# A change to a kernel

A Trainium2 kernel in Tile. Each change is traced through the code before it is run; then its result is given, and at the end why.

## The inputs

From the reference program:

~~~python
D_MODEL = 1024
BATCH = 1
SEQ = 256
DEPTH = 4
N_MIXERS = 3
N_A = (DEPTH + 2) // 3
N_B = (DEPTH + 1) // 3
N_C = DEPTH // 3
EPS = 1e-6
GM_CHUNK = 128
GM_GROUPS = 8
GM_INNER = 2 * D_MODEL
GM_GROUP_DIM = GM_INNER // GM_GROUPS
MLA_HEADS = 8
MLA_Q_RANK = D_MODEL // 4
MLA_KV_RANK = D_MODEL // 8
MLA_NOPE = 128
MLA_ROPE = 64
MLA_V = 128
ROPE_THETA = 10000.0
ATTN_BLOCK = 128
HG_HEADS = 8
HG_DK = 128
HG_DV = D_MODEL // HG_HEADS
HG_CHUNK = 64
FF_DIM = 2816
CONV_W = 3
kernel_name = 'hybrid_gmlp_mla_hgrn2_convffn_adaln'
~~~

The reference program's inputs, by name, type and shape:

~~~text
x: float32 [1, 256, 1024]
c: float32 [1, 1024]
positions: int32 [1, 256]
ada_w: float32 [4, 1024, 6144]
ada_b: float32 [4, 6144]
mix_norm_g: float32 [4, 1024]
ffn_norm_g: float32 [4, 1024]
gm_w_in: float32 [2, 1024, 4096]
gm_ln_g: float32 [2, 2048]
gm_ln_b: float32 [2, 2048]
gm_w_s: float32 [2, 8, 128, 128]
gm_b_s: float32 [2, 8, 128]
gm_w_out: float32 [2, 2048, 1024]
mla_w_a: float32 [1, 1024, 448]
mla_q_norm_g: float32 [1, 256]
mla_kv_norm_g: float32 [1, 128]
mla_w_qb: float32 [1, 256, 1536]
mla_w_kvb: float32 [1, 128, 2048]
mla_w_o: float32 [1, 1024, 1024]
hg_lb: float32 [4, 1024]
hg_w_in: float32 [1, 1024, 4096]
hg_norm_g: float32 [1, 128]
hg_w_o: float32 [1, 1024, 1024]
ff_w_up: float32 [4, 1024, 5632]
ff_conv_w: float32 [4, 3, 5632]
ff_conv_b: float32 [4, 5632]
ff_w_down: float32 [4, 2816, 1024]
final_g: float32 [1024]
~~~

## The kernel

This version passes the check below. Parts that the changes do not touch are left out, as marked.

~~~python
import contextlib
import math
from contextlib import ExitStack
import numpy as np
import concourse.bass as bass
from concourse import mybir
F32 = mybir.dt.float32
F32R = mybir.dt.float32r
I32 = mybir.dt.int32
U8 = mybir.dt.uint8
AF = mybir.ActivationFunctionType
ALU = mybir.AluOpType
AX = mybir.AxisListType
PSUM = bass.MemoryType.PSUM
D = 1024
S = 256
L = 4
P = 128
KC = D // P
EPS = 1e-6
NF = 22
GI = 2048
NRAW = 5
GAPS = [3, 0, 5, 4, 7, 3, 4, 0]
GAPW = 7
GAPBIG = 4
LAST = 2
GCH = 6
KOUT = 1
VVAT = (1, 1)
ESACT = 1
OUTS = ((0, 0, 4), (0, 4, 4), (1, 0, 4), (1, 4, 4))
CONVAT = (3,)
SQACT = [3, 7]
WARM = 12
FIRST = "a0 d v0 a1 a2 d v1 a3 v2 a4 d v3 a5 v4 a6 d v5 a7 v6 p v7"
DMA_AHEAD = 1
LAG = 2
OLAG = 1
ROPE = 1
MLA_ADA = 6
HGF = 2
HGO = "o0 o1 s0 a0 o2 s1 a1 n0 o3 s2 n1 w0 s3 n2 w1 n3 w2 w3"
ENDLAG = 1
STLAG = 3
ADA_P = [(0, 5), (1, 2), (1, 3), (2, 4), (2, 5), (3, 1), (3, 3), (3, 4), (3, 5)]
ADA_D = [(0, 2), (0, 3), (0, 4), (1, 0), (1, 1), (1, 4), (1, 5), (2, 0), (2, 1), (2, 2), (2, 3), (3, 0), (3, 2)]
RATE = {("mix", 0): (0.05, 0.4), ("u", 0): (0.1, 0.9), ("go", 0): (0.35, 0.7), ("up", 0): (0.05, 0.05),
        ("dn", 0): (0.0, 0.8), ("mix", 1): (1.85, 0.6), ("up", 1): (0.05, 0.2), ("dn", 1): (0.0, 0.85),
        ("mix", 2): (0.05, 0.4), ("lev", 2): (0.9, 0.25), ("hout", 2): (0.25, 1.05), ("up", 2): (0.0, 0.15),
        ("dn", 2): (0.1, 1.0), ("mix", 3): (0.1, 1.6), ("u", 3): (0.05, 1.5), ("go", 3): (0.2, 1.25),
        ("up", 3): (0.35, 0.0), ("dn", 3): (0.0, 0.7)}
MAGIC = 12582912.0
TWO_PI = 2.0 * math.pi
_COLS = {}
_n = 0
for _name, _w in (("mix_g", 32), ("ada_b", 192), ("ffn_g", 32), ("final_g", 8), ("qg", 2), ("kvg", 1),
                  ("gmlb", 32), ("lb", 32), ("hgn", 1)):
    _COLS[_name] = _n
    _n += _w
NPRM = _n
def col(name, i=0):
    return _COLS[name] + i
def consts():
    c = {}
    sel = np.zeros((P, 4), np.float32)
    sel[np.arange(4) * 32, np.arange(4)] = 1.0
    c["sel"] = sel
    c["ident"] = np.eye(P, dtype=np.float32)
    p = np.arange(P) % 32
    t = np.arange(32)
    m = np.zeros((P, 6, 32), np.int32)
    m[:, 0] = p[:, None] == t[None, :]
    for i, s in enumerate((1, 2, 4, 8, 16)):
        same = (p[:, None] // (2 * s)) == (t[None, :] // (2 * s))
        m[:, 1 + i] = same & ((p[:, None] // s) % 2 == 0) & ((t[None, :] // s) % 2 == 1)
    c["gmask"] = m
    inv = (10000.0 ** (-np.arange(0, 64, 2) / 64.0)).astype(np.float32)
    r = np.arange(P)
    c["freq"] = np.stack([inv[r % 32], np.where(r % 64 < 32, -1.0, 1.0).astype(np.float32)], 1).astype(np.float32)
    return c
def build(ctx, tc, A, out, stages=None):
# ... lines 83 to 86 left out
    one = ctx.enter_context(tc.tile_pool(name="one", bufs=1))
    wp = ctx.enter_context(tc.tile_pool(name="wp", bufs=1))
    tp = ctx.enter_context(tc.tile_pool(name="tp", bufs=1))
    pp = ctx.enter_context(tc.tile_pool(name="pp", bufs=1, space=PSUM))
    def big(name, shape=(P, 2048), dt=F32):
        return tp.tile(list(shape), dt, tag="big", name=name, bufs=10)
    def t1(name, w=256, dt=F32):
        return tp.tile([P, w], dt, tag="t1", name=name, bufs=6)
    def t2(name, shape=(P, 512), dt=F32):
        return tp.tile(list(shape), dt, tag="t2", name=name, bufs=3)
    def sm(name, w, dt=F32):
        return tp.tile([P, w], dt, tag="sm", name=name, bufs=6)
    def acc(name, shape=(P, 512)):
        return pp.tile(list(shape), F32, tag="acc", name=name, bufs=4)
    def misc(name, shape=(P, 512)):
        return pp.tile(list(shape), F32, tag="misc", name=name, bufs=3)
    x = one.tile([P, KC, S], F32, name="x")
    prm = one.tile([P, NPRM], F32, name="prm")
    for i in range(2):
        nc.sync.dma_start(x[:, 4 * i : 4 * i + 4, :], A["x"][:, 4 * i : 4 * i + 4, :])
    cin = one.tile([P, 8], F32, name="cin")
    nc.scalar.dma_start(cin[:], A["c"])
    n0, n1 = _COLS["ada_b"] + 48, _COLS["lb"]
    nc.scalar.dma_start(prm[:, :n0], A["prm"][:, :n0])
    sel = one.tile([P, 4], F32, name="sel")
    nc.scalar.dma_start(sel[:], A["sel"])
    ident = one.tile([P, P], F32, name="ident")
    gmask = one.tile([P, 6, 32], U8, name="gmask")
    freq = one.tile([P, 2], F32, name="freq")
    def late_consts():
        with tc.issue_after(state["lastdma"]):
            nc.sync.dma_start(prm[:, n1:], A["prm"][:, n1:])
            nc.sync.dma_start(ident[:], A["ident"])
            nc.sync.dma_start(freq[:], A["freq"])
            gm32 = t1("gm32", 192, I32)
            nc.sync.dma_start(gm32[:], A["gmask"].rearrange("p a b -> p (a b)"))
        dve.tensor_copy(gmask[:], gm32[:].rearrange("p (a b) -> p a b", a=6))
    onesw = one.tile([P, P], F32, name="ones")
    pool.memset(onesw[:], 1.0)
    ones = onesw[:, 0:32]
    epsc = one.tile([P, 1], F32, name="epsc")
    pool.memset(epsc[:], EPS)
    cact = one.tile([P, 8], F32, name="cact")
    act.activation(cact[:], cin[:], AF.Silu)
    def crep(kc):
        return cact[:, kc : kc + 1].broadcast_to([P, 32])
    plan = []
    def want(aps):
        plan.extend(aps)
    state = {"dma": 0, "conv": 0, "use": 0, "ahead": 2, "chain": (), "left": 99, "tag": "raw", "p": 0.0, "d": 0.0, "gap": 0, "rate": {"p": 0.0, "d": 0.0}}
    raws = []
    ready = []
    halves = []
    def dma_next():
        ap, n = plan[state["dma"]]
        raw = wp.tile([P, 2048], F32, tag="raw", name=f"raw{state['dma']}", bufs=NRAW)
        state["dma"] += 1
        if state["dma"] == 1:
            nc.sync.dma_start(raw[:, :1024], ap[:, :1024])
            raw_, ap = raw[:, 1024:], ap[:, 1024:]
        else:
            raw_ = raw[:, :n]
        i = nc.sync.dma_start(raw_, ap)
        state["lastdma"] = getattr(i, "ins", i)
        raws.append((raw, n))
    def conv_half():
        if not halves:
            if state["dma"] == state["conv"]:
                if state["dma"] == len(plan):
                    return
                dma_next()
            raw, n = raws.pop(0)
            ready.append([])
            halves.extend((raw, o, min(1024, n - o), state["conv"]) for o in range(0, n, 1024))
            state["conv"] += 1
        raw, o, w, n = halves.pop(0)
        wh = wp.tile([P, 1024], F32R, tag="wh", name=f"wh{n}_{o}", bufs=5)
        wl = wp.tile([P, 1024], F32R, tag="wl", name=f"wl{n}_{o}", bufs=5)
        with contextlib.ExitStack() as es:
            for ins in state["chain"]:
                es.enter_context(tc.issue_after(ins))
            act.copy(wh[:, :w], raw[:, o : o + w])
            i = dve.tensor_tensor(wl[:, :w], raw[:, o : o + w], wh[:, :w].bitcast(F32), op=ALU.subtract)
            state["sub"] = getattr(i, "ins", i)
        ready[-1].append((wh, wl))
    def unit(ahead=None, more=DMA_AHEAD):
        u = state["use"]
        ahead = state["ahead"] if ahead is None else ahead
        while state["dma"] < min(len(plan), u + ahead + (more if u else 0)):
            dma_next()
        while state["conv"] < min(len(plan), u + ahead) or halves:
            conv_half()
        state["use"] += 1
        r = ready.pop(0)
        pacing()
        return r
    def pace(kind, l, left=None, tag=None):
        state["rate"] = dict(zip("pd", RATE[kind, l]))
        state["gap"] = GAPS[2 * l + (kind in ("up", "dn"))]
        if left is not None:
            state["left"] = left
        if tag is not None:
            state["tag"] = tag
    def hl(parts, o, n):
        i, r = divmod(o, 1024)
        return parts[i][0][:, r : r + n], parts[i][1][:, r : r + n]
    def mm3(ps, lh, ll, rh, rl, start, stop):
        pe.matmul(ps, lh, rh, start=start, stop=False)
        pe.matmul(ps, lh, rl, start=False, stop=False)
        i = pe.matmul(ps, ll, rh, start=False, stop=stop)
        state["mm"] = getattr(i, "ins", i)
        return i
    mod = one.tile([P, L, 48], F32, name="mod")
    amul = one.tile([P, L, 2, 8], F32, name="amul")
    gate = one.tile([P, L, 2, 8], F32, name="gate")
    def mod_post(l, b0, n):
        part, c = divmod(b0, 8)
        m = mod[:, l, b0 : b0 + n]
        if part in (1, 4):
            name = "mix_g" if part == 1 else "ffn_g"
            g = prm[:, col(name, l * 8 + c) : col(name, l * 8 + c) + n]
            dve.scalar_tensor_tensor(amul[:, l, part // 4, c : c + n], m, 1.0, g, op0=ALU.add, op1=ALU.mult)
        elif part in (2, 5):
            dve.tensor_scalar_add(gate[:, l, part // 5, c : c + n], m, 1.0)
    def mod_store(l, b0, n, ps):
        tr = t1("adat", 32 * n)
        dve.transpose(tr[:], ps)
        c0 = col("ada_b", l * 48 + b0)
        dve.tensor_tensor(mod[:, l, b0 : b0 + n], tr[:].rearrange("p (b i) -> p b i", i=32)[:, :, 0], prm[:, c0 : c0 + n], op=ALU.add)
        mod_post(l, b0, n)
    late = []
    pend = [None, None]
    adaps = pp.tile([P, 2, 256], F32, tag="ada", name="adaps", bufs=1)
    def ada_tile(name, shape):
        if state["tag"] == "big":
            return big(name, shape)
        return wp.tile(list(shape), F32, tag="raw", name=name, bufs=NRAW)
    def ada_tensor(l, u):
        def load(i):
            raw = ada_tile(f"adaw{l}_{u}_{i}", (P, 2, 4, 256))
            nc.sync.dma_start(raw[:].rearrange("p a b c -> p (a b c)"), A["adap"][ADA_P.index((l, u)), i])
            def run():
                h = ADA_P.index((l, u)) % 2
                ps = adaps[:, h, :]
                if i == 0 and pend[h] in late:
                    late.remove(pend[h])
                    pend[h][1]()
                for k in range(2):
                    kc = 2 * i + k
                    for j in range(4):
                        pe.matmul(ps[32 * j : 32 * j + 32, :], crep(kc), raw[:, k, j, :], start=kc == 0, stop=kc == KC - 1,
                                  tile_position=(0, 32 * j))
                if i == 3:
                    pend[h] = (state["use"], lambda: mod_store(l, 8 * u, 8, ps), (l, u))
                    late.append(pend[h])
            return run
        return [lambda i=i: load(i) for i in range(4)]
    def ada_vector(l, u):
        cur_ = {}
        def load(g, half):
            raw = ada_tile(f"adaw{l}_{u}_{g}{half}", (P, 4, 512))
            nc.sync.dma_start(raw[:].rearrange("p a b -> p (a b)"), A["adad"][ADA_D.index((l, u)), g, half])
            def run():
                if half == 0:
                    cur_[g] = tp.tile([P, 512], F32, tag="aacc", name=f"aacc{l}_{u}{g}", bufs=1)
                t = cur_[g]
                for k in range(4):
                    kc = 4 * half + k
                    if kc == 0:
                        dve.tensor_scalar_mul(t[:], raw[:, k, :], cact[:, kc : kc + 1])
                    else:
                        dve.scalar_tensor_tensor(t[:], raw[:, k, :], cact[:, kc : kc + 1], t[:], op0=ALU.mult, op1=ALU.add)
                def end():
                    ps = misc(f"adv{l}_{u}{g}", (P, P))
                    with tc.issue_after(state["mm"]):
                        for j in range(4):
                            pe.matmul(ps[32 * j : 32 * j + 32, :], ones, t[:, P * j : P * j + P], start=True, stop=True,
                                      tile_position=(0, 32 * j))
                    mod_store(l, 8 * u + 4 * g, 4, ps[:])
                if half == 1:
                    late.append((state["use"] + ENDLAG, end, (l, u)))
            return run
        return [lambda g=g, h=h: load(g, h) for g in range(2) for h in range(2)]
    firsts = {}
    def ada_first(l, c):
        raw = wp.tile([P, KC, 4, 64], F32, tag="raw", name=f"adaf{c}", bufs=NRAW)
        nc.sync.dma_start(raw[:].rearrange("p a b c -> p (a b c)"), A["ada0"][l, c])
        ps = misc(f"adaf{c}", (P, 64))
        with contextlib.ExitStack() as es:
            if "pe" in firsts:
                es.enter_context(tc.issue_after(firsts["pe"]))
            for kc in range(KC):
                for j in range(4):
                    i = pe.matmul(ps[32 * j : 32 * j + 32, :], crep(kc), raw[:, kc, j, :], start=kc == 0, stop=kc == KC - 1,
                                  tile_position=(0, 32 * j))
            firsts["pe"] = getattr(i, "ins", i)
        firsts[c] = ps
    def first_store(l, c):
        tr = t1(f"adaft{c}", 64)
        dve.transpose(tr[:], firsts[c][:])
        for e in range(2):
            b = 8 * e + c
            dve.tensor_tensor(mod[:, l, b : b + 1], tr[:, 32 * e : 32 * e + 1], prm[:, col("ada_b", l * 48 + b) : col("ada_b", l * 48 + b) + 1],
                              op=ALU.add)
        mod_post(l, 8 + c, 1)
    todo = {"p": [], "d": []}
    loaded = {"p": [], "d": []}
    owner = {"p": [], "d": []}
    def ada_load(m):
        if todo[m]:
            loaded[m].append((state["use"], todo[m].pop(0)(), state["tag"] == "big"))
    def ada_run(m):
        if not loaded[m]:
            ada_load(m)
        if loaded[m]:
            loaded[m].pop(0)[1]()
            owner[m].pop(0)
    def flush(upto=None, mid=0):
        for e in list(late):
            if e[0] - mid < state["use"] if upto is None else e[2] <= upto:
                late.remove(e)
                e[1]()
    def need(l, u):
        for m in "pd":
            while owner[m] and min(owner[m]) <= (l, u):
                ada_run(m)
        flush((l, u))
    def pacing():
# ... lines 315 to 317 left out
        for m in "pd":
            while loaded[m] and loaded[m][0][0] + 2 <= state["use"] and not (m == "p" and left <= GAPW):
                ada_run(m)
        for m in "pd":
# ... lines 322 to 326 left out
        if left <= GAPW and len(loaded["p"]) < state["gap"]:
            tag, state["tag"] = state["tag"], "big" if sum(e[2] for e in loaded["p"]) < GAPBIG else "raw"
            ada_load("p")
            state["tag"] = tag
    def stat_add(ps, sq, first, last):
        for j in range(4):
            pe.matmul(ps[32 * j : 32 * j + 32, :64], ones, sq[:, 64 * j : 64 * j + 64], start=first, stop=last,
                      tile_position=(0, 32 * j))
    def stat_new(name):
        return misc(name, (P, 64))
    def rms_bc(ps, n, name, pieces=1):
        sd = sm(f"sd{name}", 64)
        i0 = act.activation(sd[:], ps[:], AF.Sqrt, bias=epsc[:], scale=1.0 / n)
        rs = sm(f"rs{name}", 64)
        i1 = dve.reciprocal(rs[:], sd[:])
        state["chain"] = (getattr(i0, "ins", i0), getattr(i1, "ins", i1))
        bc = [misc(f"bc{name}", (P, S // pieces)) for i in range(pieces)]
        for j in range(4):
            i, o = divmod(64 * j, S // pieces)
            pe.matmul(bc[i][:, o : o + 64], sel[:, j : j + 1].broadcast_to([P, P]), rs[:], start=True, stop=True)
        return bc[0] if pieces == 1 else bc
    cur = {"sq": []}
    def square_chunk(c):
# ... lines 350 to 356 left out
        if c == 0:
            act.activation(sm("warm", 1)[:], sq[:, 0:1], AF.Sqrt)
        cur["sq"].append((sq, c))
        while len(cur["sq"]) > (STLAG if c < KC - 1 else 0):
            sq, i = cur["sq"].pop(0)
            stat_add(cur["st"], sq, i == 0, i == KC - 1)
    hh = one.tile([P, KC, S], F32R, name="hh")
    hlo = one.tile([P, KC, S], F32R, name="hlo")
    def modulate_chunk(l, which, c, bc):
        b = 24 * which + c
        sh = mod[:, l, b : b + 1]
        t = t1("nt")
        dve.scalar_tensor_tensor(t[:], x[:, c, :], amul[:, l, which, c : c + 1], bc, op0=ALU.mult, op1=ALU.mult)
        act.activation(hh[:, c, :], t[:], AF.Identity, bias=sh)
        dve.scalar_tensor_tensor(hlo[:, c, :], t[:], sh, hh[:, c, :].bitcast(F32), op0=ALU.add, op1=ALU.subtract)
    def modulated(l, which):
        bc = rms_bc(cur["st"], D, f"n{l}{which}")
        while loaded["p"]:
            ada_run("p")
        need(l, 1 + 3 * which)
        for c in range(KC):
            modulate_chunk(l, which, c, bc[:])
            if c in CONVAT:
                conv_half()
    def residual(l, which, c, ps):
        need(l, 2 + 3 * which)
        dve.scalar_tensor_tensor(x[:, c, :], ps, gate[:, l, which, c : c + 1], x[:, c, :], op0=ALU.mult, op1=ALU.add)
        square_chunk(c)
    def split(h, lo, src):
        act.copy(h, src)
        dve.tensor_tensor(lo, src, h.bitcast(F32), op=ALU.subtract)
    def pair(name, apart):
        if apart:
            return [acc(f"{name}a", (P, S))[:], misc(f"{name}b", (P, S))[:]]
        t = acc(name, (P, 2, S))
        return [t[:, 0, :], t[:, 1, :]]
    def hilo(name, n):
        t = [[], []]
        for i in range((n + 7) // 8):
            for e in range(2):
                t[e].append(big(f"{name}{'hl'[e]}{i}", (P, 8, S), F32R))
        def view(e):
            def at_(c, w=1):
                v = t[e][c // 8]
                return v[:, c % 8, :] if w == 1 else v[:, c % 8 : c % 8 + w, :]
            return at_
        return view(0), view(1)
    def proj_pair(src_h, src_l, nk, name, outer=False):
        w = unit()
        ps = acc(name, (P, 2, S))
# ... lines 407 to 419 left out
    def proj_tok(blocks, name, sink, b0=0):
        for b in range(b0, blocks):
            ps = [acc(f"{name}{b}{t}") for t in range(2)]
            for half in range(2):
                w = unit()
                for k in range(4):
                    kc = half * 4 + k
                    a, bl = hl(w, k * 512, 512)
                    for t in range(2):
                        mm3(ps[t][:], hh[:, kc, t * P : t * P + P], hlo[:, kc, t * P : t * P + P], a, bl, kc == 0, kc == KC - 1)
                    if k == 1:
                        flush(mid=1)
            for t in range(2):
                sink(b, t, ps[t])
    def proj_tok_first(name, sink, start=None):
        ps = [acc(f"{name}{i}") for i in range(4)]
        def chunk(kc):
            if kc % 2 == 0:
                firsts["w"] = unit(1, 0) if start else unit(2)
            with contextlib.ExitStack() as es:
                if start and kc < KC - 1:
                    es.enter_context(tc.issue_after(firsts["pe"]))
                for b in range(2):
                    a, bl = hl(firsts["w"], (kc % 2) * 1024 + b * 512, 512)
                    for t in range(2):
                        mm3(ps[2 * b + t][:], hh[:, kc, t * P : t * P + P], hlo[:, kc, t * P : t * P + P], a, bl, kc == 0, kc == KC - 1)
            firsts["pe"] = state["mm"]
        if start:
            start(chunk)
        else:
            for kc in range(KC):
                chunk(kc)
        for i in range(4):
            sink(i // 2, i % 2, ps[i])
    hk = lambda k: hh[:, k, :]
    lk = lambda k: hlo[:, k, :]
    def gmlp_units(j):
        want([(A["gmv"][j, i], 2048) for i in range(8)])
        want([(A["gmu"][j, i], 2048) for i in range(8)])
        want([(A["gmo"][j, i], 2048) for i in range(8)])
    def gmlp(l, j, start=None):
        v = [big(f"v{t}") for t in range(2)]
        sums = sm("vsum", 8)
        def sink(b, t, ps):
            i = act.activation(v[t][:, 512 * b : 512 * b + 512], ps[:], AF.Gelu_apprx_tanh, accum_out=sums[:, 4 * t + b : 4 * t + b + 1])
            state["gelu"] = getattr(i, "ins", i)
# ... lines 466 to 471 left out
        def squares(q):
            for t in range(2):
                jk = t2("jk")
                act.activation(jk[:], v[t][:, 512 * q : 512 * q + 512], AF.Square, bias=nsh[:, t : t + 1],
                               accum_out=ss[:, 4 * t + q : 4 * t + q + 1])
        dve.tensor_reduce(nsh[:], sums[:].rearrange("p (t q) -> p t q", t=2)[:, :, 0:3], axis=AX.X, op=ALU.add)
        dve.tensor_scalar_mul(nsh[:], nsh[:], -4.0 / (3 * GI))
        for q in range(3):
# ... lines 480 to 494 left out
        for h in range(2):
            ps = misc("rsum")
            pe.matmul(ps[:], onesw[:], wr[:, 0, 4 * h : 4 * h + 4, :].rearrange("p g t -> p (g t)"), start=True, stop=True)
            act.copy(rsum[:, 4 * h : 4 * h + 4, :].rearrange("p g t -> p (g t)"), ps[:])
        wsp = big("wsp", (P, 2, 8, P))
# ... lines 500 to 502 left out
        rs = sm("vrs", 2)
        dve.tensor_reduce(mu[:], sums[:].rearrange("p (t q) -> p t q", t=2), axis=AX.X, op=ALU.add)
        dve.tensor_scalar_mul(nmu[:], mu[:], -1.0 / GI)
        with tc.issue_after(state["gelu"]):
            warm = act.activation(sm("warm", 1)[:], epsc[:], AF.Sqrt)
        squares(3)
        dve.tensor_tensor(mu[:], nmu[:], nsh[:], op=ALU.subtract)
        dve.tensor_tensor(mu[:], mu[:], mu[:], op=ALU.mult)
        dve.tensor_reduce(var[:], ss[:].rearrange("p (t q) -> p t q", t=2), axis=AX.X, op=ALU.add)
        dve.scalar_tensor_tensor(var[:], var[:], 1.0 / GI, mu[:], op0=ALU.mult, op1=ALU.subtract)
        root = act.activation(rs[:], var[:], AF.Sqrt, bias=epsc[:])
# ... lines 514 to 517 left out
        for q in range(4):
            sl = slice(512 * q, 512 * q + 512)
            for t in range(2):
                dve.scalar_tensor_tensor(v[t][:, sl], v[t][:, sl], nmu[:, t : t + 1], Gb[:, sl], op0=ALU.add, op1=ALU.mult)
        yh, yl = hilo("y", 16)
        pace("u", l)
        for i in range(8):
# ... lines 525 to 527 left out
            u = t2("u", (P, 2, S))
            with tc.issue_after(getattr(root, "ins", root)):
                act.activation(u[:], ps[:], AF.Gelu_apprx_tanh)
            g = i
# ... lines 532 to 583 left out
    def mla_units():
        want([(A["mla_a"][0], 2048), (A["mla_a"][1], 2048)])
        want([(A["mla_qb"][i], 2048) for i in range(2)])
        want([(A["mla_kvb"], 2048)])
        want([(A["mla_o"][i], 2048) for i in range(4)])
# ... lines 589 to 620 left out
        def rope(dst, a, b):
            ta, tb = t1("ra"), t1("rb")
            dve.tensor_tensor(ta[:], a, cs, op=ALU.mult)
            dve.tensor_tensor(tb[:], b, sn, op=ALU.mult)
            dve.tensor_tensor(dst, ta[:], tb[:], op=ALU.add)
# ... lines 626 to 634 left out
        for half in range(2):
# ... lines 636 to 653 left out
        def values(b, w=w):
            for t in range(2):
                ps = acc("vv")
                a, bl = hl(w, 1024 + 512 * b, 512)
                mm3(ps[:], ch[:, 2, t * P : t * P + P], cl[:, 2, t * P : t * P + P], a, bl, True, True)
                act.copy(vv[:, t, 512 * b : 512 * b + 512], ps[:])
# ... lines 660 to 688 left out
        def turn(h, e):
            pt = misc("pt")
            for i in range(3):
                pe.transpose(pt[:, i * P : i * P + P], e[:, i * P : i * P + P], ident[:])
            pts = t2("pts", (P, 384))
            act.copy(pts[:], pt[:, :384])
            pts_[h] = pts
        def weigh(h):
            pts = pts_.pop(h)
            po = misc("po", (P, S))
            hs = slice(h * P, h * P + P)
            pe.matmul(po[:, 0:P], vv[:, 0, hs], pts[:, 0:P], start=True, stop=True)
            pe.matmul(po[:, P:S], vv[:, 0, hs], pts[:, P : 2 * P], start=True, stop=False)
            pe.matmul(po[:, P:S], vv[:, 1, hs], pts[:, 2 * P : 3 * P], start=False, stop=True)
            split(yh(h), yl(h), po[:])
# ... lines 704 to 721 left out
        def __init__(self, l, yh, yl):
            self.l, self.yh, self.yl = l, yh, yl
            self.ps = None
        def step(self, i):
            w = unit(LAST if i == 3 else None)
            if i == 0:
                self.ps = [v for t in range(4) for v in pair(f"wo{t}", False)]
            order = [(k, t) for k in range(2) for t in range(8)] if i < 3 else [(k, t) for t in range(8) for k in range(2)]
            for k, t in order:
                a, b = hl(w, (k * 8 + t) * P, P)
                kc = 2 * i + k
                mm3(self.ps[t], a, b, self.yh(kc), self.yl(kc), kc == 0 and t % 2 == 0, kc == KC - 1 and t % 2 == 1)
            if i == 3:
                for t in range(8):
                    residual(self.l, 0, t, self.ps[t])
    def hg_units():
        for n in ("hg_f", "hg_q", "hg_i", "hg_g", "hg_o"):
            want([(A[n][i], 2048) for i in range(4)])
    def hg_bounds():
        lbp = prm[:, col("lb") : col("lb") + 32].rearrange("p (d h) -> p d h", d=4)
        mx = one.tile([P, 8], F32, name="lbmx")
        with tc.issue_after(state["sub"]):
            dve.tensor_tensor(mx[:], lbp[:, 0], lbp[:, 1], op=ALU.max)
        dve.tensor_tensor(mx[:], mx[:], lbp[:, 2], op=ALU.max)
        dve.tensor_tensor(mx[:], mx[:], lbp[:, 3], op=ALU.max)
        e = one.tile([P, 4, 8], F32, name="lbe")
# ... lines 748 to 750 left out
        su = one.tile([P, 8], F32, name="lbsu")
        dve.tensor_tensor(su[:], e[:, 0], e[:, 1], op=ALU.add)
        dve.tensor_tensor(su[:], su[:], e[:, 2], op=ALU.add)
        dve.tensor_tensor(su[:], su[:], e[:, 3], op=ALU.add)
        dve.reciprocal(su[:], su[:])
        for d in range(4):
            dve.tensor_tensor(e[:, d], e[:, d], su[:], op=ALU.mult)
        lb = one.tile([P, 2, 8], F32, name="lb")
        dve.tensor_tensor(lb[:, 0], e[:, 0], e[:, 1], op=ALU.add)
        dve.tensor_tensor(lb[:, 0], lb[:, 0], e[:, 2], op=ALU.add)
        dve.tensor_tensor(lb[:, 0], lb[:, 0], e[:, 0], op=ALU.subtract)
        dve.tensor_scalar(lb[:, 1], lb[:, 0], -1.0, 1.0, op0=ALU.mult, op1=ALU.add)
        return lb
    def hgrn(l):
# ... lines 765 to 778 left out
        for i in range(4):
            s_ = slice(2 * i, 2 * i + 2)
            with tc.issue_after(getattr(sig, "ins", sig)):
                act.activation(Pt[:, s_, :], St[:, s_, :], AF.Ln)
            dve.tensor_scalar(k[:, s_, :], St[:, s_, :], -1.0, 1.0, op0=ALU.mult, op1=ALU.add)
        for i in range(4):
            ps = proj_pair(hk, lk, KC, "hq")
# ... lines 786 to 789 left out
        def halves(t, m):
            v = t.rearrange("p h (n two m) -> p (h n) two m", two=2, m=m)
            return v[:, :, 0, :], v[:, :, 1, :]
        def grams(kx, qx, idx):
            ps = misc("gram", (P, 16, 32))
            for h in range(8):
                for b in range(8):
                    j, blk = b % 4, b // 4
                    pe.matmul(ps[32 * j : 32 * j + 32, h * 2 + blk, :], kx[:, h, 32 * b : 32 * b + 32], qx[:, h, 32 * b : 32 * b + 32],
                              start=True, stop=True, tile_position=(0, 32 * j))
            dve.copy_predicated(a32, gmask[:, idx, :].unsqueeze(1).broadcast_to([P, 16, 32]), ps[:])
        def sums(prod, n, dst, mask):
            ps = misc("psum", (P, 16, n))
            v = prod.rearrange("p (a j i) -> p a j i", a=16, j=4)
            for j in range(4):
                pe.matmul(ps[32 * j : 32 * j + 32], ones, v[:, :, j, :], start=True, stop=True, tile_position=(0, 32 * j))
            dve.copy_predicated(dst, mask.unsqueeze(1).broadcast_to([P, 16, n]), ps[:])
        iv = big("hi", (P, 2, D))
        sg = big("hsg", (P, 8, S))
        def isink(b, t, ps):
            act.copy(iv[:, t, 512 * b : 512 * b + 512], ps[:])
        def gpair(i):
            ps = proj_pair(hk, lk, KC, "hg")
            act.copy(sg[:, 2 * i : 2 * i + 2, :], ps[:])
# ... lines 814 to 821 left out
        while m <= 128:
# ... lines 823 to 838 left out
            if m < 128:
# ... lines 840 to 843 left out
                else:
                    dve.tensor_tensor(Sf, Sf, Ps[:, :, m - 1 : m].broadcast_to([P, n, m]), op=ALU.add)
                dve.tensor_tensor(Ps, Ps, Pf[:, :, m - 1 : m].broadcast_to([P, n, m]), op=ALU.add)
            if m == 1:
                sums(pr, 16, a32.rearrange("p a (i two) -> p a i two", two=2)[:, :, :, 1], gmask[:, 1, :].rearrange("p (i two) -> p i two", two=2)[:, :, 1])
            elif m <= 16:
                grams(qk, qk, 1 + lev)
            elif m == 32:
                ps = misc("g32", (P, 16, 32))
                for h in range(8):
                    for blk in range(2):
                        for j in (0, 2):
                            o = blk * P + 32 * j
                            pe.matmul(ps[32 * j : 32 * j + 32, h * 2 + blk, :], qk[:, h, o : o + 32], qk[:, h, o + 32 : o + 64],
                                      start=True, stop=True, tile_position=(0, 32 * j))
                for j in (0, 2):
                    dve.tensor_copy(at[32 * j : 32 * j + 32, :, 32 * j + 32 : 32 * j + 64], ps[32 * j : 32 * j + 32])
            elif m == 64:
                for e in range(2):
                    ps = misc("g64", (P, 8, 64))
                    for hb in range(8):
                        h, blk = (8 * e + hb) // 2, hb % 2
                        pe.matmul(ps[:64, hb, :], qk[:, h, blk * P : blk * P + 64], qk[:, h, blk * P + 64 : blk * P + P], start=True, stop=True)
                    dve.tensor_copy(at[0:64, 8 * e : 8 * e + 8, 64:128], ps[:64])
            else:
                for e in range(2):
                    ps = misc("g128", (P, 4, P))
                    for h in range(4):
                        pe.matmul(ps[:, h, :], qk[:, 4 * e + h, 0:P], qk[:, 4 * e + h, P:S], start=True, stop=True)
                    act.copy(ato[:, 4 * e : 4 * e + 4, :], ps[:])
            if m == 16:
# ... lines 875 to 878 left out
            elif m >= 16:
                gpair(lev - 4)
                if lev == 7:
                    act.activation(sg[:], sg[:], AF.Silu)
                    act.activation(sm("warm", 1)[:], sg[:, 0, 0:1], AF.Square)
                    act.activation(sm("warm", 1)[:], k[:, 0, 0:1], AF.Sqrt)
# ... lines 885 to 889 left out
        def recur(i):
            ps = (acc if i < 2 else misc)("o", (P, 2, S))
            s2 = slice(2 * i, 2 * i + 2)
            for g in range(2):
                h = 2 * i + g
                hs = slice(h * P, h * P + P)
                pe.matmul(ps[:, g, 0:P], iv[:, 0, hs], at[:, 2 * h, :], start=True, stop=True)
                pe.matmul(ps[:, g, P:S], iv[:, 0, hs], ato[:, h, :], start=True, stop=False)
                pe.matmul(ps[:, g, P:S], iv[:, 1, hs], at[:, 2 * h + 1, :], start=False, stop=True)
            sq = t2("osq", (P, 512))
            act.activation(sq[:], ps[:].rearrange("p g t -> p (g t)"), AF.Square)
            dve.tensor_tensor(o_[:, s2, :], ps[:], sg[:, s2, :], op=ALU.mult)
            sqs[i] = sq
        def root(i):
            st = misc("hst", (P, P))
            for j in range(4):
                pe.matmul(st[32 * j : 32 * j + 32, :], ones, sqs[i][:, P * j : P * j + P], start=True, stop=True, tile_position=(0, 32 * j))
            sd = t1("osd", P)
            act.activation(sd[:], st[:], AF.Sqrt, bias=epsc[:], scale=1.0 / P)
            dve.reciprocal(sd[:], sd[:])
            sqs[i] = sd
        def normed(i):
            sd = sqs[i]
            s2 = slice(2 * i, 2 * i + 2)
            bc = misc("obc", (P, 2, S))
            for j in range(4):
                pe.matmul(bc[:].rearrange("p g t -> p (g t)")[:, P * j : P * j + P], sel[:, j : j + 1].broadcast_to([P, P]), sd[:],
                          start=True, stop=True)
            dve.scalar_tensor_tensor(o_[:, s2, :], o_[:, s2, :], prm[:, col("hgn") : col("hgn") + 1], bc[:], op0=ALU.mult, op1=ALU.mult)
            split(yh(2 * i, 2), yl(2 * i, 2), o_[:, s2, :])
        sqs = {}
        pace("hout", l)
        for step in HGO.split():
            {"o": recur, "s": root, "n": normed, "w": wo.step, "a": lambda i: ada_run("p") if i < HGF else None}[step[0]](int(step[1]))
    convs = {}
    def conv_load(l):
        convs[l] = tp.tile([P, 176], F32, tag="cwb", name=f"cwb{l}", bufs=2)
        with tc.issue_after(state["lastdma"]):
            nc.sync.dma_start(convs[l][:], A["cwb"][l])
    def ffn_units(l):
        want([(A["up"][l, i], 2048) for i in range(NF)])
        for piece in range(3):
            want([(A[f"dn{piece}"][l, i], 2048 if piece < 2 else 1536) for i in range(4)])
    def ffn(l):
        gh, gl = hilo("g", NF)
        for c in range(NF):
            ps = proj_pair(hk, lk, KC, f"up{c}", c < KOUT)
            ys = []
            for e in range(2):
# ... lines 939 to 941 left out
                act.activation(y[:], ps[:, e, :], AF.Identity, bias=b, scale=w[2])
                dve.scalar_tensor_tensor(y[:, 1:], ps[:, e, : S - 1], w[1], y[:, 1:], op0=ALU.mult, op1=ALU.add)
                dve.scalar_tensor_tensor(y[:, 2:], ps[:, e, : S - 2], w[0], y[:, 2:], op0=ALU.mult, op1=ALU.add)
                ys.append(y)
            act.activation(ys[0][:], ys[0][:], AF.Silu)
            g = t1("g")
            dve.tensor_tensor(g[:], ys[0][:], ys[1][:], op=ALU.mult)
# ... lines 949 to 953 left out
        for piece in range(3):
            n = (8, 8, 6)[piece]
            for i in range(4):
                w = unit(LAST if piece == 2 and i == 3 else None)
                if piece == 0:
                    pss.append(pair(f"dn{i}", i == 3))
                for g in range(2):
                    for k in range(n):
                        kc = piece * 8 + k
                        a, b = hl(w, (g * n + k) * P, P)
                        mm3(pss[i][g], a, b, gh(kc), gl(kc), kc == 0 and (g == 0 or i == 3), kc == NF - 1 and (g == 1 or i == 3))
                    if g == 0:
                        flush(mid=1)
                if piece == 2:
                    for g in range(2):
                        residual(l, 1, 2 * i + g, pss[i][g])
    def final():
        y = big("fo", (P, KC, S))
        for c in range(KC):
            act.activation(y[:, c, :], x[:, c, :], AF.Identity, scale=prm[:, col("final_g", c) : col("final_g", c) + 1])
        bc = rms_bc(cur["st"], D, "fin", 2)
        for i, (e, c, w) in enumerate(OUTS):
            t = slice(P * e, P * e + P)
            v = y[:, c : c + w, t]
            dve.tensor_tensor(v, v, bc[e][:].unsqueeze(1).broadcast_to([P, w, P]), op=ALU.mult)
            (nc.scalar if i % 2 else nc.sync).dma_start(out[:, c : c + w, t], v)
    for kind, l in stages:
        if kind == "mix":
            if l % 3 == 0:
                gmlp_units(l // 3)
            elif l == 1:
                mla_units()
            else:
                hg_units()
        elif kind == "ffn":
            ffn_units(l)
    kind0, l0 = stages[0]
    quick = kind0 == "mix" and l0 % 3 == 0
    if not quick:
        nc.sync.dma_start(prm[:, n0:n1], A["prm"][:, n0:n1])
    warm = misc("warmup", (P, P))
    for i in range(WARM):
        pe.matmul(warm[:], onesw[:], onesw[:], start=True, stop=True)
    sq0 = big("sq0", (P, KC, S))
    for c in range(KC):
        if c in SQACT:
            act.activation(sq0[:, c, :], x[:, c, :], AF.Square)
        else:
            dve.tensor_tensor(sq0[:, c, :], x[:, c, :], x[:, c, :], op=ALU.mult)
    act.activation(sm("warm", 1)[:], sq0[:, SQACT[-1], 0:1], AF.Sqrt)
    cur["st"] = stat_new("st")
    for c in range(KC):
        stat_add(cur["st"], sq0[:, c, :], c == 0, c == KC - 1)
    for m, units in (("p", ADA_P), ("d", ADA_D)):
        for l, u in units:
            todo[m] += (ada_tensor if m == "p" else ada_vector)(l, u)
            owner[m] += [(l, u)] * 4
    early = True
    for kind, l in stages:
        if kind != "fin" and not quick and early:
            early = False
            late_consts()
        if kind == "mix":
            if not quick:
                conv_load(l)
                pace("mix", l, {0: 24, 1: 9, 2: 20}[l % 3], {0: "raw", 1: "big", 2: "raw"}[l % 3])
            if l % 3 == 0:
                if quick:
                    quick = False
                    ada_first(l, 0)
                    bc0 = rms_bc(cur["st"], D, "n0")
                    def start(chunk):
                        for step in FIRST.split():
                            if step == "d":
                                dma_next()
                                continue
                            if step == "p":
                                with tc.issue_after(state["lastdma"]):
                                    nc.sync.dma_start(prm[:, n0:n1], A["prm"][:, n0:n1])
                                conv_load(l)
                                continue
                            c = int(step[1])
                            if step[0] == "a":
                                if c:
                                    ada_first(l, c)
                                first_store(l, c)
                                modulate_chunk(l, 0, c, bc0[:])
                            else:
                                chunk(c)
                    gmlp(l, l // 3, start)
                else:
                    modulated(l, 0)
                    gmlp(l, l // 3)
            elif l == 1:
                modulated(l, 0)
                mla(l)
            else:
                modulated(l, 0)
                hgrn(l)
        elif kind == "ffn":
            modulated(l, 1)
            pace("up", l, 33, "big")
            ffn(l)
        else:
            final()
    if stages[-1][0] != "fin":
        nc.sync.dma_start(out, x[:])
def pack(i):
    f = {k: np.ascontiguousarray(np.asarray(v)) for k, v in i.items()}
    def cols(v):
        return v.reshape(-1, P).T
    def bt(W, tiles, per):
        K = W.shape[0]
        t = np.stack([W[:, c] for c in tiles])
        t = t.reshape(len(tiles) // per, per, K // P, P, P).transpose(0, 3, 1, 2, 4)
        return np.ascontiguousarray(t).reshape(len(tiles) // per, P, per * K)
    def at(W):
        n = W.shape[1] // 512
        t = W.reshape(2, 4, P, n, 512).transpose(3, 0, 2, 1, 4)
        return np.ascontiguousarray(t).reshape(n * 2, P, 2048)
    def atk(W):
        return np.ascontiguousarray(W.reshape(4, 2, P, D).transpose(0, 2, 1, 3)).reshape(4, P, 2048)
    def rng(a, n):
        return np.arange(a, a + n)
    r = consts()
    r["x"] = np.ascontiguousarray(f["x"][0].T.reshape(KC, P, S).transpose(1, 0, 2))
    r["prm"] = np.ascontiguousarray(np.concatenate(
        [cols(f[k]) for k in ("mix_norm_g", "ada_b", "ffn_norm_g", "final_g", "mla_q_norm_g", "mla_kv_norm_g", "gm_ln_b",
                              "hg_lb", "hg_norm_g")], 1))
    r["cwb"] = np.stack([np.concatenate([cols(f["ff_conv_w"][l]), cols(f["ff_conv_b"][l])], 1) for l in range(L)])
    aw = f["ada_w"]
    r["c"] = np.ascontiguousarray(cols(f["c"]))
    ap = aw.reshape(L, 4, 2, P, 6, 8, 4, 32)
    r["adap"] = np.stack([ap[l, :, :, :, u].transpose(0, 2, 1, 4, 3, 5).reshape(4, P, 2048) for l, u in ADA_P])
    ad = aw.reshape(L, 2, 4, P, 6, 2, 4, 4, 32)
    r["adad"] = np.stack([ad[l, :, :, :, u].transpose(3, 0, 2, 1, 5, 4, 6).reshape(2, 2, P, 2048) for l, u in ADA_D])
    r["ada0"] = np.ascontiguousarray(aw[:1, :, :2048].reshape(1, KC, P, 2, 8, 4, 32).transpose(0, 4, 2, 1, 5, 3, 6)).reshape(1, 8, P, 2048)
    r["pos"] = np.ascontiguousarray(np.broadcast_to(f["positions"], (P, S)))
    wi = f["gm_w_in"]
    r["gmu"] = np.stack([bt(w, [rng(t * P, P) for t in range(16)], 2) for w in wi])
    r["gmv"] = np.stack([np.concatenate([atk(w[:, GI : GI + D]), at(w[:, GI + D :])]) for w in wi])
    r["gmo"] = np.stack([bt(w, [rng(t * P, P) for t in range(8)], 1) for w in f["gm_w_out"]])
    r["gmg"] = f["gm_ln_g"]
    r["gmbs"] = f["gm_b_s"].reshape(2, -1)
    r["gmws"] = np.ascontiguousarray(f["gm_w_s"].transpose(0, 3, 1, 2))
    wa = f["mla_w_a"][0]
    x1, x2 = rng(384, 32), rng(416, 32)
    ta = [rng(0, P), rng(P, P), rng(256, P), np.concatenate([x1, x2, x1, x2]), np.concatenate([x2, x1, x2, x1])]
    r["mla_a"] = bt(wa, ta[:4], 2)
    wq = f["mla_w_qb"][0]
    tq = [rng(h * 192, P) for h in range(8)]
    for hp in range(4):
        a = [rng((2 * hp + e) * 192 + 128 + o, 32) for e, o in ((0, 0), (0, 32), (1, 0), (1, 32))]
        tq += [np.concatenate(a), np.concatenate([a[1], a[0], a[3], a[2]])]
    r["mla_qb"] = bt(wq, tq, 8)
    wk = f["mla_w_kvb"][0].reshape(P, 8, 2, P)
    r["mla_kvb"] = np.ascontiguousarray(wk.transpose(0, 2, 1, 3)).reshape(P, 2048)
    r["mla_o"] = atk(f["mla_w_o"][0])
    hw = f["hg_w_in"][0]
    for n, o in (("hg_q", 0), ("hg_f", D), ("hg_g", 3 * D)):
        r[n] = bt(hw, [rng(o + t * P, P) for t in range(8)], 2)
    r["hg_i"] = at(hw[:, 2 * D : 3 * D])
    r["hg_o"] = atk(f["hg_w_o"][0])
    up = [rng((t // 2 + NF * (t % 2)) * P, P) for t in range(2 * NF)]
    r["up"] = np.stack([bt(w, up, 2) for w in f["ff_w_up"]])
    dn = [rng(t * P, P) for t in range(8)]
    for p, (a, b) in enumerate(((0, 1024), (1024, 2048), (2048, 2816))):
        r[f"dn{p}"] = np.stack([bt(w[a:b], dn, 2) for w in f["ff_w_down"]])
    return r
def kernel(**inputs):
# ... lines 1124 to 1128 left out
    aps = {k: nc.dram_tensor(k, a.shape, mybir.dt.from_np(a.dtype), kind="ExternalInput").ap() for k, a in arrays.items()}
    out = nc.dram_tensor("out", (P, KC, S), F32, kind="ExternalOutput").ap()
    with tile.TileContext(nc) as tc, ExitStack() as ctx:
        build(ctx, tc, aps, out)
    r = run_bass_kernel_spmd(nc, [arrays], core_ids=[0])
    y = r.results[0]["out"]
    return np.ascontiguousarray(y.transpose(2, 1, 0)).reshape(1, S, D)
~~~

## The check

Each version is built for the chip and then run in the instruction-level simulator with its race detector on. The run must end, and the outputs must be finite and agree with the reference within bounds. A version can fail by a data race, a semaphore race, a deadlock, NaN or inf, wrong values, a read of memory that it has not written, or a refusal by the build. The simulator fills memory that was never written with NaN and refuses most reads of bytes that still belong to an earlier tile. Tile gives a tile its slot at its first write; tiles of one tag take their slots in the order in which the code first writes them, while other ready work may be reordered; a deadlock over slots is found when the kernel is built. The race detector takes semaphore waits and drains, with what follows from them, as order. Queue order serves between TensorE's matmuls and transposes, except in the row-tile case below; on another engine it does not order a compute instruction's write after an earlier compute instruction's read, whatever the distance. It also counts as data races, when nothing orders them, two engines on one PSUM bank and 32-partition quadrant, reads included; two matmuls from different row tiles of one tiling mode into one bank and quadrant; and two Pool instructions in which different Q7 cores both read or both write the same 16 partitions, the cores being counted from each operand's start partition. A wait on an engine's compute instruction covers its earlier compute instructions. Most reads of SBUF or PSUM bytes last written under another tensor's name are refused, padding included.

## Change 1, to the kernel above

~~~diff
--- before.py
+++ after.py
@@ -41,7 +41,6 @@
 MLA_ADA = 6
 HGF = 2
 HGO = "o0 o1 s0 a0 o2 s1 a1 n0 o3 s2 n1 w0 s3 n2 w1 n3 w2 w3"
-ENDLAG = 1
 STLAG = 3
 ADA_P = [(0, 5), (1, 2), (1, 3), (2, 4), (2, 5), (3, 1), (3, 3), (3, 4), (3, 5)]
 ADA_D = [(0, 2), (0, 3), (0, 4), (1, 0), (1, 1), (1, 4), (1, 5), (2, 0), (2, 1), (2, 2), (2, 3), (3, 0), (3, 2)]
@@ -130,6 +129,11 @@
     act.activation(cact[:], cin[:], AF.Silu)
     def crep(kc):
         return cact[:, kc : kc + 1].broadcast_to([P, 32])
+    cbc = one.tile([P, D], F32, name="cbc")
+    def late_c():
+        with tc.issue_after(state["lastdma"]):
+            nc.sync.dma_start(cbc[:], A["cb"])
+        act.activation(cbc[:], cbc[:], AF.Silu)
     plan = []
     def want(aps):
         plan.extend(aps)
@@ -242,31 +246,19 @@
             return run
         return [lambda i=i: load(i) for i in range(4)]
     def ada_vector(l, u):
-        cur_ = {}
-        def load(g, half):
-            raw = ada_tile(f"adaw{l}_{u}_{g}{half}", (P, 4, 512))
-            nc.sync.dma_start(raw[:].rearrange("p a b -> p (a b)"), A["adad"][ADA_D.index((l, u)), g, half])
+        def load(i):
+            raw = ada_tile(f"adaw{l}_{u}_{i}", (P, 2, D))
+            nc.sync.dma_start(raw[:].rearrange("p a b -> p (a b)"), A["adad"][ADA_D.index((l, u)), i])
             def run():
-                if half == 0:
-                    cur_[g] = tp.tile([P, 512], F32, tag="aacc", name=f"aacc{l}_{u}{g}", bufs=1)
-                t = cur_[g]
-                for k in range(4):
-                    kc = 4 * half + k
-                    if kc == 0:
-                        dve.tensor_scalar_mul(t[:], raw[:, k, :], cact[:, kc : kc + 1])
-                    else:
-                        dve.scalar_tensor_tensor(t[:], raw[:, k, :], cact[:, kc : kc + 1], t[:], op0=ALU.mult, op1=ALU.add)
-                def end():
-                    ps = misc(f"adv{l}_{u}{g}", (P, P))
-                    with tc.issue_after(state["mm"]):
-                        for j in range(4):
-                            pe.matmul(ps[32 * j : 32 * j + 32, :], ones, t[:, P * j : P * j + P], start=True, stop=True,
-                                      tile_position=(0, 32 * j))
-                    mod_store(l, 8 * u + 4 * g, 4, ps[:])
-                if half == 1:
-                    late.append((state["use"] + ENDLAG, end, (l, u)))
+                for e in range(2):
+                    b = 8 * u + 2 * i + e
+                    c0 = col("ada_b", l * 48 + b)
+                    dve.tensor_tensor_reduce(raw[:, e, :], raw[:, e, :], cbc[:], 1.0, prm[:, c0 : c0 + 1], ALU.mult, ALU.add,
+                                             mod[:, l, b : b + 1])
+                if i == 3:
+                    mod_post(l, 8 * u, 8)
             return run
-        return [lambda g=g, h=h: load(g, h) for g in range(2) for h in range(2)]
+        return [lambda i=i: load(i) for i in range(4)]
     firsts = {}
     def ada_first(l, c):
         raw = wp.tile([P, KC, 4, 64], F32, tag="raw", name=f"adaf{c}", bufs=NRAW)
@@ -991,6 +983,8 @@
     quick = kind0 == "mix" and l0 % 3 == 0
     if not quick:
         nc.sync.dma_start(prm[:, n0:n1], A["prm"][:, n0:n1])
+        nc.sync.dma_start(cbc[:], A["cb"])
+        act.activation(cbc[:], cbc[:], AF.Silu)
     warm = misc("warmup", (P, P))
     for i in range(WARM):
         pe.matmul(warm[:], onesw[:], onesw[:], start=True, stop=True)
@@ -1031,6 +1025,7 @@
                                 with tc.issue_after(state["lastdma"]):
                                     nc.sync.dma_start(prm[:, n0:n1], A["prm"][:, n0:n1])
                                 conv_load(l)
+                                late_c()
                                 continue
                             c = int(step[1])
                             if step[0] == "a":
@@ -1085,8 +1080,9 @@
     r["c"] = np.ascontiguousarray(cols(f["c"]))
     ap = aw.reshape(L, 4, 2, P, 6, 8, 4, 32)
     r["adap"] = np.stack([ap[l, :, :, :, u].transpose(0, 2, 1, 4, 3, 5).reshape(4, P, 2048) for l, u in ADA_P])
-    ad = aw.reshape(L, 2, 4, P, 6, 2, 4, 4, 32)
-    r["adad"] = np.stack([ad[l, :, :, :, u].transpose(3, 0, 2, 1, 5, 4, 6).reshape(2, 2, P, 2048) for l, u in ADA_D])
+    r["adad"] = np.stack([np.ascontiguousarray(aw[l, :, u * D : u * D + D].T).reshape(4, 2, P, D).transpose(0, 2, 1, 3).reshape(4, P, 2048)
+                          for l, u in ADA_D])
+    r["cb"] = np.ascontiguousarray(np.broadcast_to(f["c"], (P, D)))
     r["ada0"] = np.ascontiguousarray(aw[:1, :, :2048].reshape(1, KC, P, 2, 8, 4, 32).transpose(0, 4, 2, 1, 5, 3, 6)).reshape(1, 8, P, 2048)
     r["pos"] = np.ascontiguousarray(np.broadcast_to(f["positions"], (P, S)))
     wi = f["gm_w_in"]
~~~

### Trace

1. The diff in order.
   - `ENDLAG` goes.
   - `cbc`, [128, 1024] F32, is added to pool `one` with helper `late_c` (one sync DMA, one in-place Silu).
   - `ada_vector` becomes four loads of [128, 2, 1024], each run doing two `tensor_tensor_reduce` into `mod` columns. Tag `aacc`, the `adv` misc PSUM tile, four matmuls and the `late` entry go.
   - The non-quick path loads `cbc` directly.
   - Step "p" calls `late_c()`.
   - `pack` re-lays `adad` and adds `cb`.

2. `ENDLAG`: its only printed reader was `late.append((state["use"] + ENDLAG, ...))`, removed in the same diff. No printed line is left with an undefined name.

3. Space. `cbc` adds 4096 bytes per partition and `aacc` gives back 2048, so the total needs bytes.
   - Pool `one`: x, hh and hlo 24576; prm 332*4 = 1328; cin 32; sel 16; ident 512; gmask 192; freq 8; ones 512; epsc 4; cact 32; cbc 4096; mod 768; amul and gate 512; the lb tiles 32+128+32+64 = 256. Sum 32844.
   - Pool `tp`: big 81920, t1 6144, t2 6144, sm 6*256 = 1536, cwb 1408. Sum 97152.
   - Pool `wp`: raw 40960, wh 20480, wl 20480. Sum 81920.
   - Total 211916, about 212000 with small tiles rounded to 32 bytes. The Trainium skill's SBUF page gives about 208 KiB usable.
   The printed tiles leave about 800 bytes. gmlp, mla and rope_tables are partly left out; a private tile of 1 KiB there would overflow. No printed line shows one, so this remains a risk and not a finding.

4. Weight layout. `aw[l, :, u*D : u*D+D].T` is [out 1024, in 1024]. `reshape(4, 2, P, D)` makes out = 256*i + 128*e + p, and `transpose(0, 2, 1, 3)` then `reshape(4, P, 2048)` puts it at row p, offset 1024*e + in. So `raw[p, e, :]` holds the input weights of output 256*i + 128*e + p.
   - i=0, e=0 writes column 8u, outputs 0..127.
   - i=2, e=1 writes column 8u+5, outputs 640..767.
   - i=3, e=1 writes column 8u+7, outputs 896..1023.
   `prm[:, c0]` is the `ada_b` column of the same b, built by `cols`. `A["adad"][idx, i]` is [128, 2048], matching the rearranged raw tile.

5. The multiplier. `cb` broadcasts `f["c"]`, of batch 1 and width 1024, to [128, 1024]. Free index is the input index in natural order, as in the transposed weight. Silu is applied once on each path: `late_c` in the quick one, the direct lines in the other. A double Silu would need both. `if not quick` runs before the loop with the initial value, and "p" runs only within `if quick`, so the two exclude each other.

6. The instruction. Arguments are out, in0, in1, 1.0, bias column, MULT, ADD, accumulator output. Read that way, it yields sum(raw*cbc)*1.0 + bias. All operands are fp32 in SBUF and start at partition 0, so the different-quadrant rule for two SBUF inputs is not met. Output equals in0 element for element; an instruction with two tensor inputs cannot enter a 2-port mode, so the split-half overlap hazard does not apply. The Trainium skill does not say whether a pointer start value is legal here. It does support pointer scalars on this engine generally, and nothing printed contradicts the call.

7. Does any run read `cbc` before its writer in program order? In the quick path `late_c` comes after `v6`. Units are taken at v0, v2, v4, v6, so `use` reaches 4. The initial `rate` is 0.0 and `left` 99; printed `pace("mix", ...)` is guarded by `not quick`. Even with the 0.4 "d" rate set early, an accumulating counter would reach one load near use 3, and `loaded[m][0][0] + 2 <= state["use"]` needs 5. Pacing is partly left out, but the printed initial rate and test put every timed run past "p". The forced run through `need(0, 2)` sits in `residual`, after the whole projection. Closed on the printed lines.

8. Are the `prm` bytes written? For (0,2), c0 lies at 32+16..32+23, below n0 = 80, in the first DMA. (0,4) needs `ada_b` 32..39 (absent from none of the loads: 64..71 is below 80). Its `mod_post` reads `ffn_g` from column 224, and later layers read beyond 80; both lie in n0:n1, which "p" loads just before `late_c`.

9. Bookkeeping. Four loads and four owners per (l, u) match `owner[m] += [(l, u)] * 4`. Runs pop in order, so at i == 3 all eight `mod` columns are written, and `mod_post(l, 8*u, 8)` gives divmod part u, c 0, filling eight `gate` or `amul` columns. For example u=2 fills gate index 0, u=4 fills `amul` index 1. `need` runs every owner up to (l, u) before `residual` or `modulated` reads, so losing the vector entries in `late` does not skip any store; `late` keeps only the tensor path.

10. Waits removed with the old block: aacc reuse, PE after vector, vector transpose after PE. Their data no longer exists. `mod` now goes from the vector accumulator to ScalarE's `bias=sh` and to vector scalars. The accumulator output is an explicit operand, so tracking covers it, including the same-engine read that the VectorE page warns is stale without a wait.

11. Slots and deadlock. The new raw tiles keep 8192 bytes and the same tags, count and loading order. Each is released after its last vector operation, with no PE or PSUM step between. The later DMA into that slot must wait for the in-place vector write as well as the reads, tracked by tile. One misc allocation fewer per pair relaxes PSUM.

12. `late_c`'s neighbours. Its DMA follows `state["lastdma"]`, already issued, and the `conv_load` DMA. Silu on ScalarE waits only for that DMA, which waits for no slot, as `cbc` is in pool `one`, the only tile of its name, and written once. No cycle arises. In the non-quick path the DMA sits beside the `prm` load, unconstrained.

13. Weighing. Layout, ownership, first writes and ordering close. The riskiest new access is the in-place `tensor_tensor_reduce` reading `cbc`; `late_c()` at "p", ahead of any run allowed by the `+ 2 <= use` test, closes its initialisation. What remains is the narrow SBUF margin with unseen tiles, and the legality of the pointer start value, both build refusals. A pass is forecast, with H as the alternative.

Verdict before the run: it passes the check (chance of passing: 69 in 100).

### Result

The version passed the check. It also gave the right result on a Trainium2 chip.

## Why change 1 passed

A near version read memory that it had not written, or went out of bounds:

~~~text
RuntimeError: Attempt to read data for sbuf tensor cbc_85 (id: 16) accessed memory that's uninitialized
~~~

From that version to this one:

~~~diff
--- before.py
+++ after.py
@@ -121,5 +121,4 @@
             nc.sync.dma_start(gm32[:], A["gmask"].rearrange("p a b -> p (a b)"))
         dve.tensor_copy(gmask[:], gm32[:].rearrange("p (a b) -> p a b", a=6))
-        late_c()
     onesw = one.tile([P, P], F32, name="ones")
     pool.memset(onesw[:], 1.0)
@@ -985,4 +984,6 @@
     if not quick:
         nc.sync.dma_start(prm[:, n0:n1], A["prm"][:, n0:n1])
+        nc.sync.dma_start(cbc[:], A["cb"])
+        act.activation(cbc[:], cbc[:], AF.Silu)
     warm = misc("warmup", (P, P))
     for i in range(WARM):
@@ -1025,4 +1026,5 @@
                                     nc.sync.dma_start(prm[:, n0:n1], A["prm"][:, n0:n1])
                                 conv_load(l)
+                                late_c()
                                 continue
                             c = int(step[1])
~~~

`cbc` is a new buffer whose first reader after its own in-place Silu is `dve.tensor_tensor_reduce(raw[:, e, :], raw[:, e, :], cbc[:], ...)`. The place most easily broken is where its writer stands in program order. When the first stage is mix of layer 0, `late_c()` runs at step "p", after `v6` and before `v7`. That comes before the remaining work of `gmlp` and before any printed forced run. The other start loads `cbc` and applies Silu directly under `if not quick`.

The near version called `late_c()` at the end of `late_consts()`. On the quick path `if kind != "fin" and not quick and early` is false in the first trip, because `quick` is cleared only inside that stage. `late_consts()` therefore runs at the second trip, after all of `gmlp(0)`. Vector work for (0, 2) is forced in stage 0 by `need(l, 2 + 3 * which)` in `residual`, or earlier by `pacing`. It read `cbc` before any write, which fits "sbuf tensor cbc_85 ... uninitialized". The message names the buffer but not the reading instruction; a stage-0 `ada_vector` run is the likely one.

The rule is the checker's, shown by the message: for most reads, bytes must be written before they are read. The writer must come first in the code for Tile to order the read after it.

The trace in hindsight. Step 7 decided it: writer at "p", no timed load before it at the initial `rate` of 0.0, forced run in `residual`. It rests partly on a guess about `pacing` and `gmlp`, whose lines are partly left out; the pass settles the order for this input.

Step 9, "filling eight `gate` or `amul` columns": for u = 0 and 3, `mod_post` fills neither. Step 11, "One misc allocation fewer per pair": this holds for each two loads; each (l, u) made two `adv` tiles, one per `g`, and loses both. Step 12, "written once": `cbc` is written twice, by the DMA and by the in-place Silu. None of these alters the conclusion.

The sum of 211916 bytes in step 3 recounts. The result settles its doubt about unseen tiles, and the one in step 6 about the pointer start value.

To carry over. When a change adds a constant buffer loaded late, find the first stage that can force a reader on each start path, and check that the call writing the buffer comes before it in the code, including calls guarded by flags such as `quick`.
